# A change to a kernel

A Trainium2 kernel in raw Bass. Each change is traced through the code before it is run; then its result is given, and at the end why.

## The inputs

From the reference program:

~~~python
D_MODEL = 1024
BATCH = 1
SEQ = 256
DEPTH = 1
N_META = 16
D_MIX = D_MODEL
D_HYENA = D_MIX // 2
D_HGRN = D_MIX - D_HYENA
HYENA_ORDER = 2
SHORT_CONV = 3
FILTER_EMB = 33
FILTER_BANDS = (FILTER_EMB - 1) // 2
FILTER_HIDDEN = 64
DECAY_TARGET = 1e-2
FAST_DECAY_PCT = 0.3
SLOW_DECAY_PCT = 1.5
HGRN_HEAD_DIM = 128
HGRN_HEADS = D_HGRN // HGRN_HEAD_DIM
CHUNK = 64
N_GROUPS = 8
EXPERTS_PER_GROUP = 8
N_EXPERTS = N_GROUPS * EXPERTS_PER_GROUP
TOP_K = 2
D_EXPERT = D_MODEL // 2
MOE_BLOCK = 128
D_HYENA_PROJ = (HYENA_ORDER + 1) * D_HYENA
D_HGRN_PROJ = 5 * D_HGRN
D_IN_PROJ = D_HYENA_PROJ + D_HGRN_PROJ
EPS = 1e-6
DEPTH_2 = 2
N_MEM = 256
N_BRANCH = 5
BRANCH_WIDTH = D_MODEL // 2
N_HEADS = 4
HEAD_DIM = BRANCH_WIDTH // N_HEADS
SB_BLOCK = 128
GMLP_BLOCK = 128
GM_GROUPS = 4
CONV_WIDTH = 4
ROPE_BASE = 10000.0
_first_inputs = second_inputs
_narrow_inputs = second_inputs
_drawn_inputs = setup_inputs
def setup_inputs(seed=0):
    out = dict(first_inputs(seed))
    for name, value in second_inputs(seed + 1).items():
        if name != "x":
            out[name + "_2"] = value
    return out
def setup_inputs(seed=0):
    import zlib
    import numpy as np
    out = dict(_drawn_inputs(seed))
    spreads = {}
    factors = {'lb_bwd': 4.615,
     'b_fgate_2': 26.088,
     'hgrn_norm': 3.975,
     'filt_freq': 3.375,
     'hyena_norm': 2.772,
     'norm_ffn': 3.011}
    for name, (base, spread) in spreads.items():
        noise = np.random.default_rng([zlib.crc32(name.encode()), seed]).standard_normal(out[name].shape)
        drawn = base * np.exp(spread * noise) if base else spread * noise
        out[name] = jnp.asarray(drawn.astype(out[name].dtype))
    for name, factor in factors.items():
        out[name] = (out[name] * factor).astype(out[name].dtype)
    return out
~~~

## The kernel

This version passes the check below. Parts that the changes do not touch are left out, as marked.

~~~python
import math
from contextlib import ExitStack
import numpy as np
import concourse.bass as bass
from concourse import mybir
F32 = mybir.dt.float32
I32 = mybir.dt.int32
ALU = mybir.AluOpType
ACT = mybir.ActivationFunctionType
AX = mybir.AxisListType.X
P = 128
D = 1024
KD = D // P
SEQ = 256
META = 16
T = META + SEQ
HALF = D // 2
HY = 3 * HALF // P
HG = 5 * HALF // P
CH = 64
NCH = 4
CHH = T // NCH
MIDH = CHH // 2
assert NCH * CHH == T
NF = T
TW = [P, P, T - 2 * P]
NE, NG, EPG = 64, 8, 8
CAP = 32
GRP = 4
NGRP = NE // GRP
FE = HALF
LAYERS = 2
NH, HD = 4, 128
NC2 = SEQ // CH
NBR = 5
FG = 32
EXPERT_W = 7312
PEELED = NH + 2
EPS = 1e-6
MAGIC = 12582912.0
TWO_PI_HI = 6.28125
TWO_PI_LO = 2 * math.pi - 6.28125
BIG = 1e30
SCALE = HD ** -0.5
WSLOT = 4096
LN_EXP = "natural_log_exp_and_others"
RING = 6
# ... lines 48 to 55 stand in the diff
RING2 = 3
SLOT2 = (2, 0, 1)
UNIT_GROUPS = [("gm_v",), ("sb_v",), ("sb_q",), ("sb_k",), ("mem_k",), ("sb_z", "xa_q"), ("mem_v",), ("xa_z",), ("ml_q", "ml_k"),
               ("ml_v",), ("ml_o",), ("ml_z",), ("rt_q", "rt_k"), ("rt_v",), ("gm_u",), ("rt_z", "gm_z")]
MEM_GROUPS = (("mem_k",), ("mem_v",))
ON_TOKENS = ("mem_v", "sb_v", "ml_v", "rt_v", "gm_v")
MERGE_ORDER = (4, 0, 1, 3, 2)
SHARED_W = 28300
class Pack:
    def __init__(self):
        self.parts, self.at, self.n = [], {}, 0
    def add(self, name, a):
        a = np.asarray(a, np.float32)
        full = np.zeros((P, a.shape[1]), np.float32)
        full[: a.shape[0]] = a
        self.at[name] = (self.n, a.shape[1])
        self.parts.append(full)
        self.n += a.shape[1]
    def array(self):
        return np.ascontiguousarray(np.concatenate(self.parts, axis=1))
def tiles_of(a):
    out = np.zeros((3 * P, a.shape[1]), np.float32)
    out[: a.shape[0]] = a
    return out.reshape(3, P, -1).transpose(1, 0, 2).reshape(P, -1)
def shape_constants():
    c = Pack()
    i = np.arange(P)
    c.add("ident", np.eye(P))
    c.add("ones", np.ones((P, P)))
    c.add("before", i[:, None] < i[None, :])
    c.add("notbefore", i[:, None] >= i[None, :])
    rot = np.zeros((P, P))
    rot[np.arange(64) + 64, np.arange(64)] = -1
    rot[np.arange(64), np.arange(64) + 64] = 1
    c.add("rot", rot)
    c.add("keymask", np.concatenate([i[:, None] < np.arange(SEQ)[None, :], i[:, None] < i[None, :]], axis=1))
    s = np.arange(P)
    t = np.arange(CHH)
    c.add("causal", s[:, None] <= t[None, :])
    c.add("anticausal", s[:, None] >= t[None, :])
    half = HD // 2
    inv = (np.float32(10000.0) ** (-(np.arange(half, dtype=np.float32) / np.float32(half)))).astype(np.float32)
    c.add("inv_freq", np.concatenate([inv, inv])[:, None])
    sel = np.zeros((4, 4, P))
    sel[np.arange(4), np.arange(4)] = 1
    c.add("sel", sel.reshape(4, -1))
    c.add("run", np.broadcast_to((np.arange(T) % CHH != 0)[None], (P, T)))
    c.add("zeros", np.zeros((4, SEQ)))
    c.add("slots", np.broadcast_to(np.arange(CAP)[None], (P, CAP)))
    c.add("eight", np.broadcast_to(np.arange(8)[None], (P, 8)))
    c.add("eps", np.full((P, 1), EPS))
    c.add("eps_squared", np.full((P, 1), EPS * EPS))
    return c
def layer_constants():
    c = Pack()
    i = np.arange(P)
    earlier = np.zeros((P, SEQ))
    earlier[:, :P] = np.where(i[:, None] <= i[None, :], 0.0, -BIG)
    c.add("causal_neg", earlier)
    lg = np.log(1.0 - 2.0 ** (-5.0 - np.arange(NH)))
    weight = np.zeros((P, NH, 3 * P))
    for at, kt, qs in ((0, 0, np.arange(SEQ)), (SEQ, 1, np.arange(P, SEQ))):
        ks = kt * P + i
        age = qs[None, :] - ks[:, None]
        w = np.where((qs // CH)[None, :] >= (ks // CH)[:, None], np.exp(lg[:, None, None] * np.abs(age)[None]) * SCALE, 0.0)
        weight[:, :, at:at + len(qs)] = w.transpose(1, 0, 2)
    c.add("rt_weight", weight.reshape(P, -1))
    return c
def filter_constants():
    c = Pack()
    th = np.pi * (2 * np.arange(NF) + 1) / (2 * T)
    ang = np.arange(T)[:, None] * th[None, :]
    c.add("cos", tiles_of(np.cos(ang)))
    c.add("sin", tiles_of(np.sin(ang)))
    c.add("icos", tiles_of(np.cos(ang).T / T))
    c.add("isin", tiles_of(np.sin(ang).T / T))
    return c
def filter_features():
    c = Pack()
    f = np.float32
# ... lines 136 to 174 left out
        self.eng, self.sem, self.base, self.n = eng, sem, 0, 0
# ... lines 176 to 206 left out
def build_program(nc, d, spot):
    with ExitStack() as ctx:
        named = {}
        def sem(name):
            if name not in named:
                named[name] = nc.alloc_semaphore(name)
            return named[name]
# ... lines 214 to 240 left out
        conv = m1.take(HY, T)
# ... lines 242 to 392 left out
        def layers_pe(pe):
            for plan in plans:
# ... lines 395 to 399 left out
                def strip(name, s, lhs=an):
# ... lines 401 to 422 left out
                def project(name, lhs=an):
                    for i in range(2 if name in ON_TOKENS else 4):
                        (on_tokens if name in ON_TOKENS else strip)(name, i, lhs)
# ... lines 426 to 470 left out
                for hd in range(NH):
                    if hd + 1 < NH:
                        sb_logits(hd + 1)
                    strip("sb_z", hd)
# ... lines 475 to 478 left out
                    strip("xa_q", hd)
# ... lines 480 to 500 left out
                for hd in range(NH):
                    if hd + 1 < NH:
                        xa_logits(hd + 1)
                    strip("ml_q", hd)
# ... lines 505 to 512 left out
                    strip("ml_k", hd)
# ... lines 514 to 531 left out
                strip("ml_z", 0)
# ... lines 533 to 545 left out
                strip("ml_z", 1)
                strip("ml_z", 2)
                strip("ml_z", 3)
                w("ml_vc", 2, 2)
                for hd in range(NH):
                    if hd + 1 < NH:
                        ml_front(hd + 1)
                    strip("rt_q", hd)
# ... lines 554 to 558 left out
                    strip("rt_k", hd)
# ... lines 560 to 576 left out
                strip("gm_u", 0)
                strip("gm_u", 1)
                w("rt_rot", 4, 4)
                rt_front(0)
                strip("gm_u", 2)
                strip("gm_u", 3)
                w("rt_vc", 2, 2)
                for hd in range(NH):
                    if hd + 1 < NH:
                        rt_front(hd + 1)
                    strip("rt_z", hd)
# ... lines 588 to 591 left out
                    strip("gm_z", hd)
# ... lines 593 to 627 left out
        def layers_act(act):
# ... lines 629 to 631 left out
            for plan in plans:
# ... lines 633 to 761 left out
                def head_rstd(tag, at):
                    w(f"{tag}_var", 1, 1)
                    link(act.activation(xr(hn_r), ps[:, at:at + 2, :].rearrange("p a b -> p (a b)"), ACT.Ln, bias=eps))
                    act.activation(xr(hn_r), xr(hn_r), ACT.Exp, scale=-0.5).then_inc(sem(f"{tag}_r"), 1)
                take("rt_v", 0, rt_v[:, 0, :])
                head_rstd("mlh", 6)
# ... lines 768 to 778 left out
                for p in range(PAIRS):
# ... lines 780 to 787 left out
                    if p == 1:
                        head_rstd("rth", 2)
# ... lines 790 to 1081 left out
        mem_sq = xr(conv[:, 4:HY, :])[:, 0:KD * SEQ].rearrange("p (a b) -> p a b", b=SEQ)
# ... lines 1083 to 1091 left out
        def _(sp):
# ... lines 1093 to 1098 left out
            for u, unit in enumerate(UNIT_ORDER):
                if u >= 3:
                    sp.wait_ge(sem("strip"), 4 * (u - 2))
# ... lines 1102 to 1131 left out
        def _(pe):
# ... lines 1133 to 1136 left out
            def strip(n):
# ... lines 1138 to 1148 left out
                last.then_inc(sem("strip"), 1)
# ... lines 1150 to 1155 left out
            strip(0)
            pe.wait_ge(sem("hid_act"), 1)
            pe.matmul(ps[0:64, 2, 0:T], fw2[0:64, :], hid[0:64, :], start=True, stop=True).then_inc(sem("hid"), 1)
            for n in range(1, 4):
                strip(n)
# ... lines 1161 to 1170 left out
            for n in range(4, LEAD):
                strip(n)
# ... lines 1173 to 1187 left out
            def conv_stage(n):
                o, k = n // 8, n % 8
                if k == 0:
# ... lines 1191 to 1193 left out
                    for tt in range(3):
                        for c in range(4):
                            last = pe.transpose(ps[0:TW[tt], TURN_BANK[tt], c * P:(c + 1) * P], conv[:, c, tt * P:tt * P + TW[tt]], ident)
# ... lines 1197 to 1217 left out
            for n in range(LEAD, WOVEN):
                strip(n)
                if n % 2:
                    conv_stage((n - LEAD) // 2)
            strip(WOVEN)
# ... lines 1223 to 1230 left out
            def head_sum(hd):
                bank, half = HEAD_SUMS[hd]
                pe.wait_ge(sem("sq_head"), hd + 1)
                pe.matmul(ps[:, bank, half * SEQ:(half + 1) * SEQ], ones, head_sq[:, hd, :], start=True, stop=True).then_inc(sem("ss_head"), 1)
            def between(it, i):
                kind, n = BETWEEN[2 * it + i]
                if kind == "conv":
                    conv_stage(n)
                elif kind == "strip":
                    if n == 30:
                        pe.wait_ge(sem("rstd_head"), 2)
                    strip(n)
            def mixed(k):
                return conv[:, k, META:T] if k < 4 else hg[:, k - 4, META:T]
            for it in range(2 * NH):
# ... lines 1246 to 1262 left out
                between(it, 0)
# ... lines 1264 to 1271 left out
                between(it, 1)
# ... lines 1273 to 1303 left out
            for n in range(4):
                pe.matmul(ps[:, 4 + n // 2, n % 2 * SEQ:(n % 2 + 1) * SEQ], w_out[n][:, KD - 1, :], mixed(KD - 1),
                          start=False, stop=(n % 2 == 1), skip_group_check=True).then_inc(sem("strip"), 1)
            for n in range(4, KD):
# ... lines 1308 to 1311 left out
                last.then_inc(sem("strip"), 1)
# ... lines 1313 to 1396 left out
        def _(act):
# ... lines 1398 to 1401 left out
            act.wait_ge(sem("in_const"), 16)
            act.wait_ge(sem("ss_mix"), 1)
            norm_rstd(act, ac, rstd, ps[:, 3, 0:T], D, eps, sem("rstd_mix"))
            act.wait_ge(sem("hid_arg"), 1)
            act.activation(hid[0:64, :], hid[0:64, :], ACT.Sin).then_inc(sem("hid_act"), 1)
            def log_forget(it):
                hd, bwd, b = it // 2, it % 2, it % 2
                act.activation(f_rel[:, b, :], hg[:, 4 + 4 * bwd + hd, :], ACT.Ln, bias=lb[:, bwd, 0, hd:hd + 1],
                               scale=lb[:, bwd, 1, hd:hd + 1]).then_inc(sem("log_f"), 1)
            def scan_exp(it):
                b = it % 2
                act.wait_ge(sem("cum"), it + 1)
                act.activation(f_q[:, b, :], f_rel[:, b, :], ACT.Exp).then_inc(sem("scan_exp"), 1)
                act.activation(f_kk[:, b, :], f_rel[:, b, :], ACT.Exp, scale=-1.0).then_inc(sem("scan_exp"), 1)
                act.activation(decay[:, b, :], decay[:, b, :], ACT.Exp).then_inc(sem("scan_exp"), 1)
            for n in range(WOVEN + 1):
                j = strip_of(n)
                if j == 1:
                    act.wait_ge(sem("hid_arg"), 2)
                    act.activation(hid[0:64, :], hid[0:64, :], ACT.Sin).then_inc(sem("hid_act"), 1)
                if n == 20:
                    act.wait_ge(sem("strip_out0"), 7)
                    log_forget(0)
                if n == 21:
                    scan_exp(0)
                if n == LEAD:
                    for i in range(12):
                        o, part, ft = i // 6, i // 3 % 2, i % 3
                        act.wait_ge(sem("spectrum_ps"), i + 1)
                        act.copy(spectra[0:TW[ft], ft, 2 * o + part, :], ps[0:TW[ft], 4 + i % 4, :]).then_inc(sem("spectrum"), 1)
                    act.wait_ge(sem("rope_arg"), 1)
                    act.activation(xr(rope), xr(rope), ACT.Sin).then_inc(sem("rope"), 1)
                    act.preload_act_table_set(LN_EXP)
                    act.wait_ge(sem("lb_diff"), 1)
                    act.activation(lb[:, :, 0, :], lb[:, :, 0, :], ACT.Exp).then_inc(sem("lb_exp"), 1)
                act.wait_ge(sem("strip"), n + 1)
                if n == WOVEN:
                    act.wait_ge(sem("convolved"), 5)
                    act.copy(padded[:, j % 4, 1:T + 1], ps[:, 3, 0:T]).then_inc(sem("late_out"), 1)
                elif j < HY:
                    if j == 0:
                        act.wait_ge(sem("edges"), 1)
                    if j >= 4:
                        act.wait_ge(sem("convolved"), j - 3)
                    act.copy(padded[:, j % 4, 1:T + 1], strip_at(n)).then_inc(sem(f"strip_out{n % 2}"), 1)
                elif 24 <= j < 28:
                    act.copy(hg[:, j - HY, :], strip_at(n)).then_inc(sem(f"strip_out{n % 2}"), 1)
                else:
                    act.activation(sig[:, n % 2, :], strip_at(n), ACT.Exp, scale=-1.0).then_inc(sem("strip_exp"), 1)
            for c in range(NCH):
                act.wait_ge(sem("vt_ps"), c + 1)
                act.copy(vt[c][0:CHH, :], ps[0:CHH, 6 + c % 2, :]).then_inc(sem("vt"), 1)
            def head_squares(hd):
                act.wait_ge(sem("head"), hd + 1)
                act.activation(head_sq[:, hd, :], hg[:, 4 + hd, META:T], ACT.Square).then_inc(sem("sq_head"), 1)
            def head_rstd(hd):
                act.wait_ge(sem("ss_head"), hd + 1)
                bank, half = HEAD_SUMS[hd]
                norm_rstd(act, ac, head_sq[:, hd, :], ps[:, bank, half * SEQ:(half + 1) * SEQ], P, eps, sem("rstd_head"))
            def between(it, i):
                kind, n = BETWEEN[2 * it + i]
                if kind != "strip":
                    return
                j = strip_of(n)
                act.wait_ge(sem("strip"), n + 1)
                if j < HY:
                    act.wait_ge(sem("convolved"), j - 3)
                    act.copy(padded[:, j % 4, 1:T + 1], ps[:, 3, 0:T]).then_inc(sem("late_out"), 1)
                else:
                    c = j - 28
                    if c >= 2:
                        act.wait_ge(sem("gate"), c - 1)
                    act.activation(sig[:, c % 2, :], ps[:, 3, 0:T], ACT.Exp, scale=-1.0).then_inc(sem("late_out"), 1)
                    act.copy(hg[:, 16 + c, :], ps[:, 3, 0:T]).then_inc(sem("late_out"), 1)
            act.wait_ge(sem("strip_out0"), WOVEN // 2)
            act.wait_ge(sem("strip_out1"), WOVEN // 2)
            for it in range(2 * NH):
                if it < 2 * NH - 1:
                    log_forget(it + 1)
                act.wait_ge(sem("keys_ps"), it + 1)
# ... lines 1482 to 1499 stand in the diff
            head_rstd(2)
            head_squares(NH - 1)
            head_rstd(NH - 1)
            act.wait_ge(sem("mixed_hg"), NH)
            act.wait_ge(sem("mixed_hy"), NH)
            act.dma_start(xr(mem_t0), d["mem"]).then_inc(sem("in_mem"), 16)
            act.wait_ge(sem("in_mem"), 16)
            norm_squares(act, mem_t0, mem_sq, sem("sq_mem"))
            act.wait_ge(sem("strip_out0"), 16)
            act.wait_ge(sem("strip_out1"), 16)
            act.dma_start(xr(router), d["router"]).then_inc(sem("in_router"), 16)
            norm_squares(act, x_tok, an, sem("sq_ffn"))
            act.wait_ge(sem("ss_mem"), 1)
            norm_rstd(act, ac, hn_mem, ps[:, 4, 0:SEQ], D, eps, sem("rstd_mem"))
            act.wait_ge(sem("ss_ffn"), 1)
            norm_rstd(act, ac, rstd[:, 0:SEQ], ps[:, 2, 0:SEQ], D, eps, sem("rstd_ffn"))
            for n in range(2 * KD):
                act.wait_ge(sem("xn_ps"), n + 1)
                act.copy(xn[:, n // KD, (n % KD) * P:(n % KD + 1) * P], ps[:, 3 + n % 4, 0:P]).then_inc(sem("xn"), 1)
            act.wait_ge(sem("route_arg"), 1)
            act.activation(small[:, 4:6, 0:8], small[:, 4:6, 0:8], ACT.Exp).then_inc(sem("route_exp"), 1)
            act.activation(small[:, 14:16, 0:1], small[:, 14:16, 0:1], ACT.Exp).then_inc(sem("route_exp"), 1)
            def expert_group(it, mem_job=None):
                act.wait_ge(sem("back_ps"), it + 1)
                act.copy(back, ps[:, 7, 0:SEQ]).then_inc(sem("back"), 1)
                act.wait_ge(sem("unit_free"), it * 12 + 6 + 4)
                act.activation(gate_e, ps[:, 0, :], ACT.Exp, scale=-1.0).then_inc(sem("gate_exp"), 1)
                if mem_job is not None:
                    act.wait_ge(sem("mem_ps"), mem_job + 1)
                    if mem_job < NH:
                        act.copy(mem_k0[:, mem_job, :], ps[:, 6, 0:SEQ]).then_inc(sem("mem_kv"), 1)
                    else:
                        act.copy(mem_v0[:, mem_job - NH, :], ps[:, 6, :]).then_inc(sem("mem_kv"), 1)
                act.wait_ge(sem("mid_ps"), it + 1)
                act.copy(xr(mid_t), ps[:, 6, :]).then_inc(sem("mid_t"), 1)
            for it in range(PEELED):
                expert_group(it, it)
            act.wait_ge(sem("rounds"), 1)
            n_rounds = act.value_load(rounds[0:1, 0:1], min_val=1, max_val=SEQ // CAP)
            with act.Fori(PEELED, n_rounds * NGRP) as it:
                expert_group(it)
        @block.vector
        def _(dve):
            vc = Chain(dve, sem("dve_chain"))
            link, tick = vc.link, vc.tick
            dve.memset(padded[:, :, 0:1], 0.0)
            dve.memset(padded[:, :, T + 1:T + 2], 0.0).then_inc(sem("edges"), 1)
            def short_conv(j):
                if j < LEAD:
                    job_evacuated(dve, j)
                else:
                    late_evacuated(dve, WOVEN + j - LEAD)
                src = padded[:, j % 4, :]
                y = conv[:, j, :]
                link(dve.tensor_scalar(y, src[:, 0:T], P1("conv_w", j), P1("conv_b", j), ALU.mult, ALU.add))
                link(dve.scalar_tensor_tensor(y, src[:, 1:T + 1], P1("conv_w", HY + j), y, ALU.mult, ALU.add))
                dve.scalar_tensor_tensor(y, src[:, 2:T + 2], P1("conv_w", 2 * HY + j), y, ALU.mult, ALU.add).then_inc(sem("convolved"), 1)
                if j < 4:
                    dve.wait_ge(sem("convolved"), j + 1)
                    dve.nop().then_inc(sem("z"), 1)
            dve.wait_ge(sem("in_param1"), 16)
            dve.wait_ge(sem("rstd_mix"), 1)
            dve.wait_ge(sem("ss_mix"), 1)
            for k in range(KD):
                dve.scalar_tensor_tensor(a[:, k, :], h[:, k, :], P1("norm_mix", k), rstd, ALU.mult, ALU.mult).then_inc(sem("normed_mix"), 1)
            for i in range(2):
                dve.wait_ge(sem("hid"), i + 1)
                ph, wr = hid[0:64, :], wrap[0:64, :]
                link(dve.tensor_scalar(ph, ps[0:64, 2, 0:T], P1(f"filt_b{i + 1}", rows=64), P1("filt_freq", rows=64), ALU.add, ALU.mult))
                link(dve.tensor_scalar(wr, ph, 0.5 / math.pi, MAGIC, ALU.mult, ALU.add))
                link(dve.tensor_scalar(wr, wr, -MAGIC, None, ALU.add))
                link(dve.scalar_tensor_tensor(ph, wr, -TWO_PI_HI, ph, ALU.mult, ALU.add))
                link(dve.scalar_tensor_tensor(ph, wr, -TWO_PI_LO, ph, ALU.mult, ALU.add))
                dve.tensor_scalar(ph, ph, math.pi * (1 - 1e-7), -math.pi * (1 - 1e-7), ALU.min, ALU.max).then_inc(sem("hid_arg"), 1)
            for j in range(4):
                short_conv(j)
            dve.wait_ge(sem("in_w3"), 32)
            n = 0
            for tt in range(3):
                for c in range(4):
# ... lines 1580 to 1615 left out
            def conv_stage(n):
# ... lines 1617 to 1640 left out
                else:
                    c = k - 4
                    z = conv[:, c, :]
# ... lines 1644 to 1646 left out
                    dve.tensor_tensor(z, z, conv[:, 4 * (o + 1) + c, :], ALU.mult).then_inc(sem("z"), 1)
# ... lines 1648 to 1695 left out
            def between(it, i):
                kind, n = BETWEEN[2 * it + i]
                if kind == "conv":
                    conv_stage(n)
                elif kind == "strip" and strip_of(n) < HY:
                    short_conv(strip_of(n))
                elif kind == "strip":
                    late_evacuated(dve, n)
                    c = strip_of(n) - 28
                    e = sig[:, c % 2, :]
                    link(dve.tensor_scalar(e, e, 1.0, None, ALU.add))
                    link(dve.reciprocal(e, e))
                    dve.tensor_tensor(hg[:, 16 + c, :], hg[:, 16 + c, :], e, ALU.mult).then_inc(sem("gate"), 1)
            short_conv(LEAD)
            for it in range(2 * NH):
# ... lines 1711 to 1719 left out
                between(it, 0)
# ... lines 1721 to 1737 left out
                between(it, 1)
# ... lines 1739 to 1744 left out
            for c in range(4):
                dve.scalar_tensor_tensor(conv[:, c, META:T], conv[:, c, META:T], P1("hyena_norm", c), rstd[:, 0:SEQ], ALU.mult, ALU.mult).then_inc(sem("mixed_hy"), 1)
# ... lines 1747 to 1749 left out
            for c in range(KD):
                dve.wait_ge(sem("strip"), STRIPS + ((c | 1) if c < 4 else c) + 1)
# ... lines 1752 to 1949 left out
~~~

## The check

Each version is built for the chip and then run in the instruction-level simulator with its race detector on. The run must end, and the outputs must be finite and agree with the reference within bounds. A version can fail by a data race, a semaphore race, a deadlock, NaN or inf, wrong values, a read of memory that it has not written, or a refusal by the build. The simulator fills memory that was never written with NaN and refuses most reads of bytes that still belong to an earlier tile.

## Change 1, to the kernel above

~~~diff
--- before.py
+++ after.py
@@ -48,8 +48,8 @@
 SLOT1 = (1, 2, 0)
 UNIT_ORDER = (0, 1, 3, 4, 5, 6, 2, 7, 8, 9)
 LEAD, WOVEN, STRIPS = 8, 24, 32
-BETWEEN = (("conv", 8), ("strip", 25), ("conv", 9), ("strip", 26), ("conv", 10), ("strip", 27), ("conv", 11), ("strip", 28),
-           ("conv", 12), ("strip", 29), ("conv", 13), ("conv", 14), ("conv", 15), ("strip", 30), ("strip", 31), ("", 0))
+BETWEEN = (("strip", 25), ("conv", 8), ("strip", 26), ("conv", 9), ("strip", 27), ("conv", 10), ("strip", 28), ("conv", 11),
+           ("strip", 29), ("conv", 12), ("conv", 13), ("conv", 14), ("strip", 30), ("conv", 15), ("strip", 31), ("", 0))
 BACK_BANK = (2, 4, 5, 2)
 TURN_BANK = (2, 4, 5)
 HEAD_SUMS = ((3, 0), (3, 1), (2, 1), (6, 0))
@@ -1482,18 +1482,19 @@
                 if it >= 1:
                     act.wait_ge(sem("state_ps"), it)
                 act.copy(xr(kd_t[0:CHH]), ps[0:CHH, 7, 0:(NCH - 1) * P]).then_inc(sem("keys_t"), 1)
+                if it == 6:
+                    act.wait_ge(sem("ss_head"), 2)
+                    head_rstd(0)
+                    head_rstd(1)
                 between(it, 0)
                 if it < 2 * NH - 1:
                     scan_exp(it + 1)
                 if it in (2, 4, 6):
                     head_squares(it // 2 - 1)
+                between(it, 1)
                 if it == 6:
-                    act.wait_ge(sem("ss_head"), 2)
-                    head_rstd(0)
-                    head_rstd(1)
                     act.wait_ge(sem("z"), 12)
                     act.activation(hyena_sq, conv[:, 0:4, META:T], ACT.Square).then_inc(sem("sq_hy"), 1)
-                between(it, 1)
             act.wait_ge(sem("ss_head"), 3)
             act.wait_ge(sem("ss_hy"), 1)
             norm_rstd(act, ac, rstd[:, 0:SEQ], ps[:, 2, 0:SEQ], HALF, eps, sem("rstd_hy"))
~~~

### Trace

1. The hunks, in order.
 - `BETWEEN`: strips 25 to 29 move from `between(it, 1)` to `between(it, 0)` for it 0 to 4, and conv 8 to 12 go the other way. At it 6, strip 30 becomes slot 0 and conv 15 slot 1. It 5 (conv 13, 14) and it 7 (strip 31) are unchanged. Tensor, scalar and vector queues read this table; late strips use bank 3.
 - Scalar loop at it 6: `head_rstd(0)` and `head_rstd(1)` move ahead of `between(it, 0)`. The `z` wait and `hyena_sq` move behind `between(it, 1)`. Semaphores: `ss_head`, `rstd_head`, `z`, `sq_hy`.

2. Does the table keep every job once, in order? Strips run 25, 26, 27, 28, 29, 30, 31 and convs 8 to 15. There are sixteen entries, indexed `2 * it + i` up to 15. Each queue sees the same relative order of strips, so `late_out` still gains one for strips 24 to 27 and two for each later one. No count shifts.

3. First trip, strip 25 at it 0. The convolution channel is j=9 (`late_evacuated(dve, WOVEN + j - LEAD)` with 24+9-8=25). Scalar waits `convolved` at 9-3=6, satisfied by `short_conv(5)` before the loop. Slot 9%4=1 of `padded` is therefore free. `short_conv(9)` writes `conv[:, 9, :]`. Conv 8 has o=1, k=0, and transposes `conv[:, c]` for c 0 to 3, which is a different row. The exchange causes no overwrite.

4. Do late convs find rows 8 to 11? The vector line `dve.tensor_tensor(z, z, conv[:, 4 * (o + 1) + c, :], ALU.mult)` with o=1 reads rows 8 to 11 in conv 12 to 15. Row 11 is made by strip 27 at it 2; conv 12 starts at it 4. Program order on the vector queue puts the writer first; the unprinted start of that branch holds any completion wait.

5. Middle trip, it 3 and 4. Strip 28 (c=0) and strip 29 (c=1) write `sig` slots 0 and 1. Strip 30 (c=2) reuses slot 0 behind `act.wait_ge(sem("gate"), c - 1)`, that is gate 1, supplied by strip 28's vector job at it 3. Strip 31 waits gate 2, from it 4. Both producers precede their users.

6. Can strip 30 lock at it 6? The tensor queue has `if n == 30: pe.wait_ge(sem("rstd_head"), 2)` and now meets it in slot 0. Had scalar kept the old order, it would wait for `strip` 31 before making `rstd_head`, a cycle. The new order runs `head_rstd(0)` and `head_rstd(1)` first, then waits for the strip. On the scalar side that cycle is cut.

7. What must the tensor queue have issued earlier? `keys_ps` 7, `state_ps` 6 and `ss_head` 2. The squares arrive at scalar it 2 and it 4, so the inputs of sums 0 and 1 are ready by then. `HEAD_SUMS` puts both in bank 3, used by strips through 29, so the sums belong after strip 29 and before strip 30. The calls to `head_sum` and the key transposes lie in unprinted lines; a call between the two slots at it 6 would lock, but no printed line shows one.

8. Does strip 30 overwrite the sums early? `norm_rstd` reads bank 3 before `rstd_head` reaches 2, and the strip waits for that. The Trainium skill's PSUM page says engines sharing a bank and quadrant collide even at different columns, so this wait matters; it still stands. The explicit `ss_head` 2 wait also keeps the first read clear of the second sum's write.

9. `hyena_sq` at it 6: `z` starts with four from `short_conv`, gains four for o=0 and four for o=1, so 12 arrives with conv 15. Conv 15 is now slot 1. Scalar first completes strip 30 and `scan_exp(7)`, has no work in slot 1, then waits. The vector job of strip 30 needs `late_out`, already issued, before conv 15. No return edge appears.

10. Last trip and bank 2. Conv 15's back bank is `BACK_BANK[3]`, 2, and head sum 2 is bank 2, half 1, columns 256 to 511. A 272-column result would overlap columns 256 to 271. Sum 2 needs `sq_head` 3, from scalar it 6 after slot 0. Its tensor position is unprinted; after slot 1 it stays behind conv 15. Head 2 is read only after the loop. Strip 31 is unmoved.

11. Weighing: all printed counts agree, and no operand shape or engine changes. The riskiest move is strip 30 into bank 3 ahead of conv 15, closed by `pe.wait_ge(sem("rstd_head"), 2)` with both `head_rstd` calls moved ahead of it. Residual doubt is a hang through the unprinted `head_sum` placement. The forecast is a pass.

Verdict before the run: it passes the check (chance of passing: 69 in 100).

### Result

The version passed the check. It also gave the right result on a Trainium2 chip.

## Why change 1 passed

A near version deadlocked:

~~~text
DeadlockException: Deadlock detected!
simulate(): machine quiescent with 15 timeline(s) still parked — deadlock:
  Core 0: PE waits for ACT, ACT waits for PE.
  The program has branches, so an instruction said to be still to come may never run.
  Core 0: PE is stuck at I-938 (EventSemaphore, just before kernel.py:1148): rstd_head (Sem156) is 0 and must be >= 2. ACT I-2452 (Activation, kernel.py:20
~~~

From that version to this one:

~~~diff
--- before.py
+++ after.py
@@ -1483,4 +1483,8 @@
                     act.wait_ge(sem("state_ps"), it)
                 act.copy(xr(kd_t[0:CHH]), ps[0:CHH, 7, 0:(NCH - 1) * P]).then_inc(sem("keys_t"), 1)
+                if it == 6:
+                    act.wait_ge(sem("ss_head"), 2)
+                    head_rstd(0)
+                    head_rstd(1)
                 between(it, 0)
                 if it < 2 * NH - 1:
@@ -1488,8 +1492,4 @@
                 if it in (2, 4, 6):
                     head_squares(it // 2 - 1)
-                if it == 6:
-                    act.wait_ge(sem("ss_head"), 2)
-                    head_rstd(0)
-                    head_rstd(1)
                 between(it, 1)
                 if it == 6:
~~~

The easiest break was strip 30 moving to slot 0 of it 6. On the tensor queue `between` has `if n == 30: pe.wait_ge(sem("rstd_head"), 2)` before `strip(n)`. On the scalar queue the strip branch waits `act.wait_ge(sem("strip"), n + 1)`, 31 for n=30.

In the near version `head_rstd(0)` and `head_rstd(1)` still followed `between(it, 0)`, so each queue waited for the other. The message fits: PE is stuck with `rstd_head` 0, needing 2, and "PE waits for ACT, ACT waits for PE". The scalar instruction is only partly printed. Its line number begins with 20, so it is not in the scalar `between`, whose lines are in the 1400s; it is likely the activation in the left-out `norm_rstd` that was still to raise `rstd_head`.

This version puts `act.wait_ge(sem("ss_head"), 2)` and both `head_rstd` calls ahead of `between(it, 0)`, so `rstd_head` reaches 2 with no need of strip 30. The rule comes from the code and the message: a queue must issue what its partner waits for before it waits for work that the partner issues behind that wait. The wait itself guards bank 3, which strip 30 shares with sums 0 and 1 (`HEAD_SUMS`). In the passing kernel before the change strip 30 sat in slot 1, behind the same two calls. The `hyena_sq` wait for `z` 12 stays safe, placed after both slots.

The trace in hindsight. Step 6 decided it: it named the cycle that the near version met and the two calls that cut it; step 8 gave the reason for the wait, the shared bank 3. Steps 4, 7 and 10 rested on left-out lines: the start of the convolution branch, the tensor queue's `head_sum` calls, and the use of `BACK_BANK` for conv 15. The pass settles the doubt in step 7: no `head_sum` that `ss_head` 2 needs stands behind strip 30. It also shows no race reported around bank 2 in the simulator, and the separate chip run gave the right result. No second fault was named.

To carry over. When a job moves to an earlier slot in a table that several queues read, find each wait the job carries on one queue and check that the other queue issues the matching increments before its own wait for that job.
